# A change to a kernel

A Trainium2 kernel in Tile. Each change is traced through the code before it is run; then its result is given, and at the end why.

## The inputs

From the reference program:

~~~python
D_MODEL = 1024
BATCH = 1
SEQ = 1024
DEPTH = 2
DEC_BATCH = 1
DEC_SEQ = 32
PAST_LEN = 512
CHUNK = 64
Q_BLOCK = 128
MLA_HEADS = 4
MLA_NOPE = 64
MLA_ROPE = 32
MLA_V = 64
MLA_Q_LORA = 384
MLA_KV_LORA = 256
ROPE_THETA = 10000.0
GDN_HEADS = 4
GDN_DK = 128
GDN_DV = 128
CONV_W = 4
FOX_HEADS = 4
FOX_HD = 64
FOX_BIAS_INIT = 3.0
N_MEM = 256
MEM_HEADS = 4
MEM_HD = 128
D_FF = 4 * D_MODEL
ALPHA = (2 * DEPTH) ** 0.25
BETA = (8 * DEPTH) ** -0.25
LN_EPS = 1e-5
RMS_EPS = 1e-6
GDN_QK = GDN_HEADS * GDN_DK
GDN_V = GDN_HEADS * GDN_DV
GDN_CONV_DIM = 2 * GDN_QK + GDN_V
FOX_W = FOX_HEADS * FOX_HD
MLA_W = MLA_HEADS * MLA_V
MIX_WIDTH = MLA_W + GDN_V + FOX_W
MEM_W = MEM_HEADS * MEM_HD
IN_SPLITS = (MLA_Q_LORA, MLA_KV_LORA + MLA_ROPE, GDN_QK, GDN_QK, GDN_V, GDN_V, GDN_HEADS, GDN_HEADS,
             FOX_W, FOX_W, FOX_W, FOX_HEADS)
IN_DIM = sum(IN_SPLITS)
kernel_name = 'hybrid_streaming_encoder_step'
~~~

The reference program's inputs, by name, type and shape:

~~~text
x_prompt: float32 [1, 1024, 1024]
x_sample: float32 [1, 32, 1024]
cache_mla_ckv: float32 [2, 1, 512, 256]
cache_mla_kpe: float32 [2, 1, 512, 32]
cache_fox_k: float32 [2, 1, 512, 4, 64]
cache_fox_v: float32 [2, 1, 512, 4, 64]
cache_fox_logf: float32 [2, 1, 512, 4]
state_gdn: float32 [2, 1, 4, 128, 128]
state_gdn_conv: float32 [2, 1, 3, 1536]
cache_mem_k: float32 [2, 1, 256, 4, 128]
cache_mem_v: float32 [2, 1, 256, 4, 128]
mem_prompt: float32 [1, 256, 1024]
ln_in_g: float32 [1024]
ln_in_b: float32 [1024]
w_in: float32 [2, 1024, 3500]
qa_g: float32 [2, 384]
kva_g: float32 [2, 256]
w_uq: float32 [2, 384, 384]
w_ukv: float32 [2, 256, 512]
gdn_conv_w: float32 [2, 4, 1536]
gdn_a_log: float32 [2, 4]
gdn_dt_bias: float32 [2, 4]
gdn_norm_g: float32 [2, 128]
fox_bf: float32 [2, 4]
w_out: float32 [2, 1024, 1024]
w_xq: float32 [2, 1024, 512]
w_mk: float32 [2, 1024, 512]
w_mv: float32 [2, 1024, 512]
w_xo: float32 [2, 512, 1024]
w_ff1: float32 [2, 1024, 4096]
w_ff2: float32 [2, 4096, 1024]
ln_g: float32 [2, 3, 1024]
ln_b: float32 [2, 3, 1024]
~~~

## The kernel

This version passes the check below. Parts that the changes do not touch are left out, as marked.

~~~python
import math
from contextlib import ExitStack
import numpy as np
import concourse.bass as bass
import concourse.tile as tile
from concourse import mybir
F32 = mybir.dt.float32
F32R = mybir.dt.float32r
BF16 = mybir.dt.bfloat16
AF = mybir.ActivationFunctionType
ALU = mybir.AluOpType
AX = mybir.AxisListType
D = 1024
SEQ = 1024
NS = 32
T = SEQ + NS
PAST = 512
DEPTH = 2
NCH = 3
CW = T // NCH
CHUNKS = [(i * CW, CW) for i in range(NCH)]
ROW = 1062
H = 4
# ... lines 24 to 38 stand in the diff
        self.sb = ctx.enter_context(tc.tile_pool(name="sb", bufs=1))
        self.pp = ctx.enter_context(tc.tile_pool(name="pp", bufs=1, space=bass.MemoryType.PSUM))
# ... lines 41 to 47 stand in the diff
    def nm(self, s):
        self.n += 1
        return f"{s}_{self.n}"
    def tl(self, tag, shape, dt=F32, name="t", bufs=None):
        return self.sb.tile(list(shape), dt, tag=tag, bufs=bufs or self.BUFS[tag], name=self.nm(name))
    def col(self, name, n, bufs=1):
# ... lines 54 to 59 stand in the diff
        return self.dp.tile(shape, dt, name=self.nm(name), tag=name, bufs=2)
    def split(self, hi, lo, src, eng=None):
        self.nc.scalar.copy(hi, src)
        (eng or self.nc.vector).tensor_sub(lo, src, hi.bitcast(F32))
    def mm3(self, ps, lhs, rhs, first, last):
        mm = self.nc.tensor.matmul
        mm(ps, lhs[0], rhs[0], start=first, stop=False)
        mm(ps, lhs[0], rhs[1], start=False, stop=False)
        return mm(ps, lhs[1], rhs[0], start=False, stop=last)
    def unit(self, src, cols=1024, tags="ww"):
        lo, hi = (self.tl(t, [128, 1024], F32R, name="wu", bufs=8 if t == "w" else None) for t in tags)
        for c in range(0, cols, 512):
            raw = self.tl("ws", [128, 512], name="ws")
            self.nc.sync.dma_start(raw, src[:, c:c + 512])
            self.split(hi[:, c:c + 512], lo[:, c:c + 512], raw)
        return hi, lo
    def k3(self, u, nk):
        return [a.rearrange("p (k m) -> p k m", k=nk) for a in u]
    def rsqrt(self, out, x, eps, scale=1.0):
        self.nc.scalar.activation(out, x, AF.Ln, bias=eps, scale=scale)
        self.nc.scalar.activation(out, out, AF.Exp, scale=-0.5)
# ... lines 81 to 84 left out
        nc, I = self.nc, self.I
# ... lines 86 to 111 left out
    def layer_norm(self, Y, g, b, X, c, dst, pe="", n=4):
# ... lines 113 to 129 left out
        some = [(k // 4, slice(k % 4, k % 4 + n)) for k in range(0, 8, n)]
        wide = lambda x: x[:, None, :].to_broadcast([128, n, CW])
        for j, (i, kn) in enumerate(some):
            nc.vector.tensor_sub(Y[i][:, kn, cs], Y[i][:, kn, cs], wide(pm[:, :CW]))
            for k in range(n * j, n * j + n):
# ... lines 135 to 138 left out
                elif k:
# ... lines 140 to 145 left out
        for j, (i, kn) in enumerate(some):
            Yk = Y[i][:, kn, cs]
            nc.vector.tensor_mul(Yk, Yk, wide(rs))
            for k in range(n * j, n * j + n):
                if X is None and c == NCH - 1 and k % 2:
                    nc.vector.tensor_scalar(y(k), y(k), g[:, k:k + 1], b[:, k:k + 1], ALU.mult, ALU.add)
                else:
                    nc.scalar.activation(y(k), y(k), AF.Identity, bias=b[:, k:k + 1], scale=g[:, k:k + 1])
            if X is not None:
                hi, lo = (x[i][:, kn, cs] for x in X)
                self.split(hi, lo, Yk)
# ... lines 157 to 159 left out
    def new_x(self):
        return [[self.tl("u", [128, 4, ROW], F32R, name="X") for _ in range(2)] for _ in range(2)]
    def new_y(self, src, fill=True):
        Y = [self.tl("u", [128, 4, ROW], name="Y") for _ in range(2)]
        if fill:
            for c in range(NCH):
                self.fill_y(Y, src, c)
        return Y
    def fill_y(self, Y, src, c):
        cs = slice(c * CW, (c + 1) * CW)
        for i in range(2):
# ... lines 171 to 177 stand in the diff
            evict(c, ps[:, :CW])
    def xr(self, X):
        return lambda k, c: [x[k // 4][:, k % 4, c * CW:(c + 1) * CW] for x in X]
    def silu(self, y, n):
        nc = self.nc
        t = self.tl("x", [128, ROW], name="sg")[:, :n]
        nc.scalar.activation(t, y, AF.Exp, scale=-1.0)
        nc.scalar.activation(t, t, AF.Ln, bias=1.0)
        nc.scalar.activation(t, t, AF.Exp, scale=-1.0)
        nc.vector.tensor_mul(y, y, t)
    def gates(self, l, misc):
# ... lines 189 to 191 left out
        for t in range(NT + 1):
            n = 128 if t < NT else NS
            nc.tensor.transpose(pt[:n, 32 * t:32 * t + 32], misc[64:96, 128 * t:128 * t + n], self.ident[64:96, 64:96])
        tmp = self.tl("r", [128, 7, 108], name="gt")
# ... lines 196 to 200 left out
        nc.vector.tensor_copy(x3[:, 0:NT], pt3[:, 0:NT, 0:12])
        nc.vector.tensor_copy(x3[:NS, NT:], pt3[:NS, NT:, 0:12])
        b12 = self.prm[:, l * P_LAYER + P_B12:l * P_LAYER + P_B12 + 12]
        nc.vector.tensor_add(x3, x3, b12[:, None, :].to_broadcast([128, 9, 12]))
        nc.vector.scalar_tensor_tensor(ab, x, -1.0, x, ALU.mult, ALU.max)
        nc.scalar.activation(e, ab, AF.Exp, scale=-1.0)
# ... lines 207 to 217 left out
        nc.scalar.activation(b3, m3[:, :, 4:8], AF.Exp)
# ... lines 219 to 221 left out
        nc.gpsimd.dma_start(self.O["logf"][l, 0:SEQ].rearrange("(t p) h -> p t h", p=128), f3[:, 0:NT])
        nc.gpsimd.dma_start(self.O["logf"][l, SEQ:T], f3[:NS, NT])
        ea = S("ea", 4)
        nc.scalar.activation(ea, self.prm[:, l * P_LAYER + P_AL:l * P_LAYER + P_AL + 4], AF.Exp)
# ... lines 226 to 229 left out
        nc.vector.scalar_tensor_tensor(g3, g3, -1.0, ea[:, None, :].to_broadcast([128, 9, 4]), ALU.mult, ALU.mult)
# ... lines 231 to 242 left out
        nc.scalar.activation(eG, G, AF.Exp)
        nc.scalar.activation(eGL, GL, AF.Exp)
        nc.vector.tensor_sub(dk, GL, G)
        nc.scalar.activation(dk, dk, AF.Exp)
# ... lines 247 to 249 left out
        nc.scalar.copy(gr[:36], pr[:36, :128])
# ... lines 251 to 253 left out
    def gdn_proj(self, l, h, X, more=(), park=False):
        nc, I, O = self.nc, self.I, self.O
# ... lines 256 to 262 left out
        def conv(j):
            ct = 4 * j + h
            xp = xps[j]
            nc.gpsimd.dma_start(O["conv"][l, 0, ct], xp[:, 1024:1027])
            nc.gpsimd.dma_start(O["conv"][l, 1, ct], xp[:, 1059:1062])
            y = row(j)[:, :1059]
            cw = lambda i: self.par(l, P_CW, 4 * ct + i)
            nc.scalar.activation(y, xp[:, 0:1059], AF.Copy, scale=cw(0))
            for i in range(1, 4):
                nc.vector.scalar_tensor_tensor(y, xp[:, i:i + 1059], cw(i), y, ALU.mult, ALU.add)
# ... lines 273 to 275 left out
        def evict(j):
            def fn(c, ps):
# ... lines 278 to 280 left out
                nc.scalar.copy(xp[:, 3 + c0:3 + c0 + n], ps[:, :n])
# ... lines 282 to 284 left out
                if n < CW:
                    nc.scalar.copy(xp[:, 1030:1062], ps[:, n:])
            return fn
        if more:
            jobs = list(more)
            for j in range(3):
                xps.append(self.tl("xr"[j % 2], [128, ROW], name="xp"))
                jobs.append((self.k3(self.unit(I["w_in"][l, 4 * h + j]), 8), evict(j)))
            for c in range(NCH):
                for W, ev in jobs:
                    self.proj(W, self.xr(X), 8, ev, [c])
            for j in range(3):
                conv(j)
        else:
            for j in range(3):
                xps.append(self.tl("x", [128, ROW], name="xp"))
# ... lines 301 to 303 left out
        W = self.k3(self.unit(I["w_in"][l, 4 * h + 3]), 8)
        z = row(3)
        self.proj(W, self.xr(X), 8, lambda c, ps: nc.scalar.copy(z[:, c * CW:(c + 1) * CW], ps))
# ... lines 307 to 313 left out
        for j, n in enumerate((1059, 1059, 1059, T)):
# ... lines 315 to 331 left out
        ps = self.ps("s")
# ... lines 333 to 355 left out
        ps = lambda: self.ps("s")[:p, :32 * nt].rearrange("p (t n) -> p t n", t=nt)
# ... lines 357 to 360 left out
        py = ps()
# ... lines 362 to 364 left out
    def gdn_tri(self, h, gt, q, k):
        nc = self.nc
        Gb = self.tl("r", [128, NT, 128], name="Gb")
# ... lines 368 to 382 left out
    def gdn_inverse(self, Nt, beta):
# ... lines 384 to 386 left out
        W, pr, L = v(inv[:, 0:128], 8), v(inv[:, 128:256], 8), v(inv[:, 256:512], 16)
        R, TTw, T64 = v(inv[:, 0:256]), v(inv[:, 256:512]), v(inv[:, 512:1024])
        T, Z = T64[:, :, 0:32], T64[:, :, 32:64]
        TT, D, B = Nt, T, pr
# ... lines 391 to 417 left out
        py = self.level(Z, T, TTw, R, 4, NT)
# ... lines 419 to 460 left out
    def gdn_step(self, S, kT, qT, TT, Pt, kd, vs, eG, eGL, nb2, o, n, first=False):
# ... lines 462 to 488 left out
    def gdn_out(self, l, h, o, rq, z):
# ... lines 490 to 492 left out
        for t in range(NT):
            nc.scalar.activation(scr, o[:, t], AF.Square, scale=rq[:, t:t + 1], accum_out=ss[:, t:t + 1])
        f = self.col("of", 8, 2)
        self.rsqrt(f, ss, self.eps6, scale=1.0 / 128)
        nc.vector.tensor_mul(f, f, rq[:, :NT])
        for t in range(NT):
            nc.vector.tensor_scalar_mul(o[:, t], o[:, t], f[:, t:t + 1])
        for t in range(0, NT, 4):
# ... lines 501 to 503 left out
            for a in range(0, 512, 256):
                c0 = 128 * t + a
                b, raw = self.mix_tile("gq", 256)
                nc.vector.scalar_tensor_tensor(raw, pt[:, a:a + 256], self.par(l, P_GNG), z[:, c0:c0 + 256], ALU.mult, ALU.mult)
# ... lines 508 to 516 left out
    def gdn_head(self, l, h, gt, y):
        nc, O = self.nc, self.O
        q, k, v, z = (y[:, j] for j in range(4))
        if h < 2:
            for j, (a, c) in enumerate(((q, 1027), (k, 1027), (v, 1027), (z, SEQ))):
                nc.scalar.copy(self.samp[:, h, j], a[:, c:c + NS])
        Nt, Pt = self.gdn_tri(h, gt, q, k)
        TT, irk, nb2 = self.gdn_inverse(Nt, gt["beta"][:, :NT, h])
        cols = [128 * t for t in range(NT)]
        with self.tc.issue_after(self.last_inv):
            kd = self.token_major(self.tl("k", [128, NT, 128], name="kd"), k, cols, 128, gt["dk"][:, :, h])
            vs = self.token_major(v[:, :SEQ].rearrange("p (t n) -> p t n", t=NT), v, cols, 128, irk)
# ... lines 529 to 531 left out
        for t in range(NT):
            cs = slice(128 * t, 128 * t + 128)
            S = self.gdn_step(S, k[:, cs], q[:, cs], TT[:, t], Pt[:, t], kd[:, t], vs[:, t],
                              gt["eG"][:, t, h:h + 1], gt["eGL"][:, t, h:h + 1], nb2[:, t:t + 1], o[:, t], 128, first=t == 0)
        nc.gpsimd.dma_start(O["gdn"][l, 0, h], S)
        self.gdn_out(l, h, o, rq, z)
    def gdn_sample(self, l, gt):
        nc, I, O = self.nc, self.I, self.O
# ... lines 540 to 542 left out
        pss = self.ps("s")
        for j in range(2):
            for h in range(H):
                nc.tensor.matmul(pss[:n, 4 * j + h:4 * j + h + 1], sq[:, h, j], self.ones[:, 0:1], start=True, stop=True)
        ss = self.col("sssq", 8)
        nc.vector.memset(ss, 1.0)
        nc.vector.tensor_copy(ss[:n], pss[:n, 0:8])
        self.irk, self.nb2 = self.gdn_norms(ss[:, 4:8], gt["beta"][:, 8])
# ... lines 551 to 554 left out
        Gb, Nt, TT, W = (w[:, j] for j in range(4))
        nc.scalar.dma_start(Gb[:n], gt["gd"][None, 32:36, 0:n].to_broadcast([n, H, n]))
        for h in range(H):
            nc.vector.scalar_tensor_tensor(Gb[:n, h], Gb[:n, h], gt["G"][:n, 8, h:h + 1], self.Mg[:n, :n], ALU.subtract, ALU.min)
        nc.scalar.activation(Gb[:n], Gb[:n], AF.Exp)
# ... lines 560 to 564 left out
        for h in range(H):
            nc.vector.scalar_tensor_tensor(Nt[:n, h], pa[:n, h, 0], self.nb2[:n, h:h + 1], Gb[:n, h], ALU.mult, ALU.mult)
        nc.vector.tensor_mul(Gb[:n], pa[:n, :, 1], Gb[:n])
        x = self.tl("r", [128, 3, H, 32], name="sR")
        Z, R, T, TTw = x[:n, 0], x[:n, 1], x[:n, 2], W[:n]
        at = lambda a: a[:n, None, :].to_broadcast([n, H, 32])
# ... lines 571 to 573 left out
        for i in range(1, 5):
            nc.vector.tensor_mul(Z, Nt[:n], at(self.lev[:, i]))
            py = self.level(Z, T, TTw, R, 1, H)
            if i < 4:
                nc.scalar.copy(T, py)
            nc.vector.transpose(TTw if i < 4 else TT[:n], py)
        return TT, Gb
    def gdn_sample_step(self, l, gt, TT, Gb):
        nc, I, O = self.nc, self.I, self.O
# ... lines 583 to 592 left out
        for src, dst, sc in ((k, kd, lambda h: c(gt["dk"], h)), (v, vs, lambda h: self.irk[:n, h:h + 1])):
# ... lines 594 to 596 left out
            for h in hs:
                nc.scalar.activation(dst[:n, h], pt[:n, h], AF.Copy, scale=sc(h))
        yield
# ... lines 600 to 604 left out
        for h in hs:
            nc.vector.scalar_tensor_tensor(rr[:n, h], pk[:n, h], c(gt["eG"], h), vs[:n, h], ALU.mult, ALU.subtract)
            nc.scalar.activation(o[:n, h], pq[:n, h], AF.Copy, scale=c(gt["eG"], h))
        yield
        p2 = v4(self.ps("o"))
        for h in hs:
            nc.tensor.matmul(p2[:n, h], TT[:n, h], rr[:n, h], start=True, stop=True)
        for h in hs:
            nc.vector.tensor_scalar_mul(vr[:n, h], p2[:n, h], self.nb2[:n, h:h + 1])
        yield
# ... lines 615 to 617 left out
        for h in hs:
            nc.tensor.matmul(p4[:n, h], Gb[:n, h], vr[:n, h], start=True, stop=True)
        for h in hs:
            nc.vector.scalar_tensor_tensor(S[:, h], S[:, h], gt["eGL"][:, 8, h:h + 1], p3[:, h], ALU.mult, ALU.add)
        nc.gpsimd.dma_start(O["gdn"][l, 1].rearrange("h k v -> k h v"), S)
        nc.vector.tensor_add(o[:n], p4[:n], o[:n])
        ss, f = self.col("sss", 4), self.col("sof", 4)
        for h in hs:
            nc.scalar.activation(rr[:n, h], o[:n, h], AF.Square, scale=self.rq[:n, h:h + 1], accum_out=ss[:n, h:h + 1])
        self.rsqrt(f[:n], ss[:n], self.eps6[:n], scale=1.0 / 128)
# ... lines 628 to 630 left out
        yield
        pt = self.ps("t")
        for h in hs:
            nc.tensor.transpose(pt[:, n * h:n * h + n], o[:n, h], self.ident[:n, :n])
        b, raw = self.mix_tile("q", H * n)
        s3 = lambda a: a.rearrange("p (h n) -> p h n", h=H)
        nc.vector.scalar_tensor_tensor(s3(raw), s3(pt[:, :H * n]), self.par(l, P_GNG), z, ALU.mult, ALU.mult)
# ... lines 638 to 643 stand in the diff
        mx, sm, nm = (st[:, a:a + 4].rearrange("p (i h) -> p i h", i=2) for a in (0, 4, 8))
        nm = nm[:, 0]
        n = len(heads[0])
        pss = {}
# ... lines 648 to 654 stand in the diff
            nc.vector.tensor_max(mx[:, 0], mx[:, 0], mx[:, 1])
        nc.vector.tensor_scalar_mul(nm, mx[:, 0], -scale)
        Ps = []
        for h, pieces in enumerate(heads):
            P = self.tl("r", [128, ROW], name="P")
            k0 = 0
            for i, (nk, w, fn) in enumerate(pieces):
                nc.scalar.activation(P[:, k0:k0 + nk], pss[h, i][:, :nk], AF.Exp, bias=nm[:, h:h + 1], scale=scale,
                                     accum_out=sm[:, i, h:h + 1])
                k0 += nk
            Ps.append(P)
            self.later(None)
        if n > 1:
            nc.vector.tensor_add(sm[:, 0], sm[:, 0], sm[:, 1])
        r = self.tl("m", [128, 128], name="ri")
        nc.vector.reciprocal(sm[:, 1], sm[:, 0])
        nc.scalar.copy(r.rearrange("p (h d) -> p h d", h=2), sm[:, 1, :, None].to_broadcast([128, 2, 64]))
        self.later(lambda: self.attend_out(Ps, k0 // 128, r, V, tl, c0))
# ... lines 673 to 676 left out
    def attend_out(self, Ps, kts, r, V, tl, c0):
        nc, tc = self.nc, self.tc
        po = self.ps("o")
        with tc.issue_after(self.last_pv[-2]) if len(self.last_pv) > 1 else ExitStack():
            for k0 in range(0, kts, 2):
                ks = range(k0, min(k0 + 2, kts))
                pt = self.ps("s")
                PT = self.tl("x", [128, 2, 2, 128], name="PT")
                for k in ks:
                    for h in range(2):
                        c = 256 * (k - k0) + 128 * h
                        nc.tensor.transpose(pt[:, c:c + 128], Ps[h][:, 128 * k:128 * k + 128], self.ident)
                m = len(ks)
                nc.scalar.copy(PT[:, :m].rearrange("p i h n -> p (i h n)"), pt[:, :256 * m])
                for k in ks:
                    for h in range(2):
                        nc.tensor.matmul(po[64 * h:64 * h + 64, 0:128], V[k][:, 64 * h:64 * h + 64], PT[:, k - k0, h],
                                         start=k == 0, stop=k == kts - 1)
            mm = nc.tensor.transpose(po[:, 128:256], r, self.ident)
        self.last_pv.append(mm.ins)
        self.nmx += 1
        b, raw = self.mix_tile(("q", "ln", "q", "ln", "q")[self.nmx % 5], 128)
        nc.scalar.copy(raw, po[:, 0:128])
# ... lines 700 to 702 left out
        self.nc.tensor.matmul(ps, self.idb, m, start=False, stop=True)
    def attend_sample(self, kk, q, kn, K, Vn, Vp, mask, scale, tl0):
# ... lines 705 to 711 left out
        P = self.tl("k", [128, ROW], name="sP")
        if mask is not None:
            nc.vector.tensor_add(P[:, 0:n], s2[:, 0:n], mask)
            new = P[:, 0:n]
# ... lines 716 to 720 left out
        nc.vector.tensor_scalar(st[:, 3:4], st[:, 0:1], st[:, 1:2], -scale, ALU.max, ALU.mult)
        nc.scalar.activation(P[:, 512:1024], s1, AF.Exp, bias=st[:, 3:4], scale=scale, accum_out=st[:, 4:5])
        nc.scalar.activation(P[:, 0:n], new, AF.Exp, bias=st[:, 3:4], scale=scale, accum_out=st[:, 5:6])
        nc.vector.tensor_add(st[:, 6:7], st[:, 4:5], st[:, 5:6])
        nc.vector.reciprocal(st[:, 7:8], st[:, 6:7])
        nc.vector.tensor_scalar_mul(P[:, 0:n], P[:, 0:n], st[:, 7:8])
        nc.vector.tensor_scalar_mul(P[:, 512:1024], P[:, 512:1024], st[:, 7:8])
        PT = self.wt([128, 5, 128], "sPT")
        def transposed():
            pt = self.ps("s")
            p2 = self.ps("s")
            for t in range(4):
                nc.tensor.transpose(pt[:, 128 * t:128 * t + 128], P[:, 512 + 128 * t:640 + 128 * t], self.ident)
            nc.tensor.transpose(p2[:n, 0:128], P[:, 0:n], self.ident)
            nc.scalar.copy(PT[:, 0:4], pt)
            nc.vector.tensor_copy(PT[:n, 4], p2[:n, 0:128])
        def out():
# ... lines 738 to 746 left out
            nc.scalar.copy(raw.rearrange("p (a n) -> p a n", a=2), po[:, :, 0:n])
# ... lines 748 to 751 left out
    def rms_chunk(self, raw, n, g):
# ... lines 753 to 762 left out
        self.rsqrt(rs, pv[:, :CW], self.eps6, scale=D / (128.0 * n))
        for i in range(n):
            nc.vector.scalar_tensor_tensor(raw[:, i], raw[:, i], g[:, i:i + 1], rs, ALU.mult, ALU.mult)
# ... lines 766 to 771 left out
    def mla_lora(self, l, X):
        I, L0 = self.I, l * P_LAYER
# ... lines 774 to 779 left out
        for i0, n, g, up in ((20, 3, P_QAG, self.up_q), (23, 2, P_KVG, self.up_kv)):
            if n == 3:
                U = [self.raw_unit(I["w_uq"][l, hp], 768) for hp in range(2)]
            else:
                U = self.raw_unit(I["w_ukv"][l])
            W = [self.k3(self.unit(I["w_in"][l, i0 + i]), 8) for i in range(n)]
            for c in range(NCH):
                raw = self.tl("x", [128, 3, CW], name="lora")
                for i in range(n):
                    self.proj(W[i], self.xr(X), 8, lambda c, ps: self.nc.scalar.copy(raw[:, i], ps), [c])
# ... lines 790 to 797 left out
    def up_q(self, l, U, raw, c):
# ... lines 799 to 802 left out
        for h in range(H):
            W = U[h // 2][:, 384 * (h % 2):384 * (h % 2) + 384].rearrange("p (k m) -> p k m", k=3)
            ps = self.ps("w")
            for k in range(3):
                nc.tensor.matmul(ps[:, :CW], W[:, k], raw[:, k], start=k == 0, stop=k == 2)
            b = self.tl("x", [128, 2, CW], F32R, name="qf")
            hi, lo = b[:, 0], b[:, 1]
            u, f = hi.bitcast(F32), lo.bitcast(F32)
            nc.scalar.copy(f[0:64], ps[0:64, :CW])
# ... lines 812 to 816 left out
            self.split(hi[0:96], lo[0:96], f[0:96])
            nc.gpsimd.dma_start(self.mqd[h, :, :, cs], b[0:96].bitcast(F32))
    def up_kv(self, l, U, raw, c):
        nc, O = self.nc, self.O
        c0, n = c * CW, min(CW, SEQ - c * CW)
        nc.gpsimd.dma_start(O["ckv"][l].rearrange("(i p) t -> p i t", p=128)[:, :, c0:c0 + CW], raw[:, :2])
        wk, wv = (U[:, a:a + 512].rearrange("p (k m) -> p k m", k=2) for a in (0, 512))
        for hp in range(2):
            ps = self.ps("w")
            for k in range(2):
                nc.tensor.matmul(ps[:, :CW], wk[:, k, 128 * hp:128 * hp + 128], raw[:, k], start=k == 0, stop=k == 1)
            b = self.tl("x", [128, 2, CW], F32R, name="kb")
            nc.scalar.copy(b[:, 0, :n], ps[:, :n])
            nc.vector.tensor_sub(b[:, 1, :n], ps[:, :n], b[:, 0, :n].bitcast(F32))
            nc.gpsimd.dma_start(self.mkd[hp, :, :, c0:c0 + n], b[:, :, :n].bitcast(F32))
            if n < CW:
                for hh in range(2):
                    nc.scalar.copy(self.mks[0:64, 2 * hp + hh], ps[64 * hh:64 * hh + 64, n:CW])
                    nc.vector.tensor_copy(self.mks[64:96, 2 * hp + hh], self.kpen[64:96])
# ... lines 836 to 842 left out
            self.park_v(self.mvd[c0 + a:c0 + b], ps, m)
    def mla_past(self, l):
        nc, I = self.nc, self.I
        self.mkp = self.dram("mkp", [2, 128, PAST])
        self.mvp = self.dram("mvp", [PAST, 256])
        U = self.raw_unit(I["w_ukv"][l])
        wk, wv = (U[:, a:a + 512].rearrange("p (k m) -> p k m", k=2) for a in (0, 512))
# ... lines 850 to 856 stand in the diff
            nc.scalar.copy(f, ps)
# ... lines 858 to 864 stand in the diff
            nc.scalar.copy(f, ps[:, :256])
            nc.gpsimd.dma_start(self.mvp[128 * t:128 * t + 128], f)
            yield
    def kpe(self, l, misc):
        nc, I, O = self.nc, self.I, self.O
        tab = self.tl("r", [128, ROW], name="tab")
        nc.sync.dma_start(tab[0:64, :T], I["tab"][0:64])
# ... lines 872 to 877 left out
        nc.gpsimd.dma_start(O["kpe"][l], t[64:96, :T])
        self.kped = self.dram("kped", [32, 2, T])
        nc.scalar.copy(s[64:96, :T], t[64:96, :T])
# ... lines 881 to 886 left out
    def park_v(self, dst, ps, n=128):
        f = self.tl("q", [128, 256], name="vb")
        self.nc.scalar.copy(f[:n], ps[:n, :256])
        self.nc.gpsimd.dma_start(dst, f[:n])
        return f
    def load_v(self, src):
        V = [self.wt([128, 4, 256], "V") for _ in range(2)]
        for i, v in enumerate(V):
# ... lines 895 to 900 left out
    def mla_head(self, h):
        A = self.tl("u", [128, 4, ROW], F32R, name="mlaA")
        hr = slice(64 * (h % 2), 64 * (h % 2) + 64)
        self.nc.sync.dma_start(A[0:96, 0:2, :T].bitcast(F32), self.mqd[h])
        self.nc.sync.dma_start(A[0:64, 2:4, :SEQ].bitcast(F32), self.mkd[h // 2, hr])
        self.nc.sync.dma_start(A[64:96, 2:4, :T].bitcast(F32), self.kped)
        return A
    def mla_sample(self, l):
        nc, I = self.nc, self.I
        K = [self.wt([128, 2, 512], "mlaK") for _ in range(2)]
        for hp in range(2):
            nc.sync.dma_start(K[hp][0:64], self.mkp[hp].rearrange("(a p) n -> p a n", a=2))
            for hh in range(2):
                nc.sync.dma_start(K[hp][64:96, hh], I["kpe_past"][l])
        Vp = self.wt([128, 4, H, 64], "mlaVp")
        nc.sync.dma_start(Vp.rearrange("p t h d -> p t (h d)"), self.mvp.rearrange("(t p) d -> p t d", p=128))
        Vn = self.sample_v(self.mvd[SEQ:T], "mlaVn")
        return lambda: self.attend_sample(96, self.mqs, self.mks, lambda h: K[h // 2][0:96, h % 2], Vn, lambda i, h: Vp[:, i, h],
                                          None, 96.0 ** -0.5, 0)
    def mla_attend(self, hp, A, V, b):
        def scores(a, q0, lo, hi):
            w = max(hi - lo, 256)
            def fn(ps):
                diag = hi == q0 + 128
                self.mm3(ps, [a[0:96, i, q0:q0 + 128] for i in range(2)],
                         [a[0:96, 2 + i, lo:lo + w] for i in range(2)], True, not diag)
                if diag:
                    self.mask(ps[:, hi - lo - 128:hi - lo], self.mmla)
            return hi - lo, w, fn
        self.attend_pair(scores, A, V, 96.0 ** -0.5, hp, hp, b)
# ... lines 931 to 937 stand in the diff
        self.foxd = self.dram("foxd", [4, 128, 2, T])
        self.fsd = self.dram("fsd", [4, 128, NS])
        self.fvd = self.dram("fvd", [T, 256])
        for i in range(4):
            W = self.k3(self.unit(I["w_in"][l, 16 + i]), 8)
            def evict(c, ps):
                cs = slice(c * CW, (c + 1) * CW)
                b = self.tl("x", [128, 2, CW], F32R, name="fb")
                nc.scalar.copy(b[:, 0], ps)
                nc.vector.tensor_sub(b[:, 1], ps, b[:, 0].bitcast(F32))
                nc.gpsimd.dma_start(self.foxd[i, :, :, cs], b.bitcast(F32))
                if i < 2 and c < NCH - 1:
                    return
                f = self.tl("q", [128, CW], name="fqk")
                nc.scalar.copy(f, ps)
                if i >= 2:
                    nc.gpsimd.dma_start(O["fk"][l, 128 * (i - 2):128 * (i - 1), cs], f)
                if c == NCH - 1:
                    nc.gpsimd.dma_start(self.fsd[i], f[:, CW - NS:])
            for c in range(NCH):
                self.proj(W, self.xr(X), 8, evict, [c])
                yield
        us = [self.unit(I["w_fv"][l, i]) for i in range(2)]
# ... lines 961 to 967 stand in the diff
            v = self.park_v(self.fvd[c0:c0 + n], ps, n)
            nc.gpsimd.dma_start(O["fv"][l, c0:c0 + n], v[:n])
            yield
    def fox_cum(self, l, gt):
        nc, I = self.nc, self.I
        f3 = gt["logf"]
# ... lines 974 to 999 left out
        for i, sgn in enumerate((1.0, -1.0)):
# ... lines 1001 to 1006 left out
    def fox_head(self, h):
# ... lines 1008 to 1016 left out
        for i in range(2):
            ld(a[64:68, 2 * i + 1, :SEQ].rearrange("r (t n) -> r t n", t=NT),
               self.frsd[8 * h:8 * h + 8, i].rearrange("t r n -> r t n"))
        return a
    def fox_sample(self, l):
        nc, I, f = self.nc, self.I, self.frd
        ld = nc.sync.dma_start
        K = [self.wt([128, 2, 512], "foxK") for _ in range(2)]
        qs, ks = (self.tl("sqk", [128, H, NS], name="fqs") for _ in range(2))
        nc.vector.memset(qs[64:66], 1.0)
        nc.vector.memset(ks[64:66], 1.0)
        for hp in range(2):
            nc.vector.memset(K[hp][64:66], 1.0)
            for hh in range(2):
                h = 2 * hp + hh
                ld(K[hp][0:64, hh], I["fk_past"][l, hp, 64 * hh:64 * hh + 64])
                ld(K[hp][64:65, hh].rearrange("p (t n) -> p t n", n=128), f[None, 32 + 4 * h:36 + 4 * h, 1, 0:128])
        for x, a in enumerate((qs, ks)):
            for h in range(H):
                ld(a[0:64, h], self.fsd[2 * x + h // 2, 64 * (h % 2):64 * (h % 2) + 64])
            ld(a[65 - x:66 - x], f[None, 0:4, x, 128:160])
        Vp = self.wt([128, 4, H, 64], "foxVp")
        ld(Vp.rearrange("p t h d -> p t (h d)"), I["fv_past"][l].rearrange("(t p) d -> p t d", p=128))
        Vn = self.sample_v(self.fvd[SEQ:T], "foxVn")
        return lambda: self.attend_sample(66, qs, ks, lambda h: K[h // 2][0:66, h % 2], Vn, lambda i, h: Vp[:, i, h],
                                          self.cst[:, C_FXS:C_FXS + NS], 64.0 ** -0.5, 6)
    def fox_attend(self, hp, A, V, b):
        nc = self.nc
        def scores(a, q0, lo, hi):
            w = max(hi - lo, 256)
            def fn(ps):
                diag = hi == q0 + 128
                qc = slice(q0, q0 + 128)
                nc.tensor.matmul(ps, a[:, 0, qc], a[:, 2, lo:lo + w], start=True, stop=False)
                nc.tensor.matmul(ps, a[0:68, 1, qc], a[0:68, 3, lo:lo + w], start=False, stop=not diag)
                if diag:
                    self.mask(ps[:, hi - lo - 128:hi - lo], self.mfox)
            return hi - lo, w, fn
        self.attend_pair(scores, A, V, 64.0 ** -0.5, hp, 6 + hp, b)
    def add_proj(self, Y, units, nk, rhs, ms, chunks=range(NCH), first=True, order=None):
        nc = self.nc
        for m in ms:
            def evict(c, ps):
                y = Y[m // 4][:, m % 4, c * CW:(c + 1) * CW]
                if first:
                    nc.vector.scalar_tensor_tensor(y, y, ALPHA, ps, ALU.mult, ALU.add)
                else:
                    nc.vector.tensor_add(y, ps, y)
            self.proj(units[m], rhs, nk, evict, chunks, order)
    def pair_units(self, src):
        U = []
        for u in range(4):
# ... lines 1069 to 1088 stand in the diff
            b = self.tl("x", [128, 2, 256], F32R, name="mkv")
            self.split(b[:, 0], b[:, 1], f)
            nc.gpsimd.dma_start(self.kvd[l][:, h, 0:512], b.rearrange("p i n -> p (i n)").bitcast(F32))
# ... lines 1092 to 1108 stand in the diff
        P = self.tl("q", [128, 2, 256], name="mP")
        st = self.col("msm", 4, 4)
        mx, sm = st[:, 0:2], st[:, 2:4]
        ps = self.ps("w").rearrange("p (b n) -> p b n", b=2)
        for b in range(2):
            self.mm3(ps[:, b], [x[:, c + 128 * b:c + 128 * b + 128] for x in q], (KV[:, 0], KV[:, 1]), True, True)
        nc.vector.tensor_reduce(mx, ps, axis=AX.X, op=ALU.max)
        nc.vector.tensor_scalar_mul(mx, mx, -scale)
        for b in range(2):
            nc.scalar.activation(P[:, b], ps[:, b], AF.Exp, bias=mx[:, b:b + 1], scale=scale, accum_out=sm[:, b:b + 1])
        nc.vector.reciprocal(sm, sm)
        for b in range(2):
            nc.vector.tensor_scalar_mul(P[:, b], P[:, b], sm[:, b:b + 1])
        return P
    def mem_out(self, P, KV, out):
        nc = self.nc
        pt = self.ps("s")
        for t in range(2):
            for b in range(2):
                nc.tensor.transpose(pt[:, 256 * t + 128 * b:256 * t + 128 * b + 128], P[:, b, 128 * t:128 * t + 128], self.ident)
        PT = self.tl("x", [128, 512], name="mPT")
        nc.scalar.copy(PT, pt)
# ... lines 1131 to 1134 left out
        nc.scalar.copy(out[0], po[:, :256])
        nc.vector.tensor_sub(out[1], po[:, :256], out[0].bitcast(F32))
    def mem_sample(self, l, qs, out):
        nc, I = self.nc, self.I
        n = NS
        scale = 128.0 ** -0.5
        KV = self.tl("u", [128, H, 2, 256], name="KVs")
        nc.sync.dma_start(KV, I["mem_past"][l])
        ps = self.ps("w")
        for h in range(H):
            nc.tensor.matmul(ps[n * h:n * h + n, :256], qs[:, h], KV[:, h, 0], start=True, stop=True, tile_position=(0, n * h))
        P = self.tl("q", [128, 256], name="msP")
        st = self.col("ssm", 8, 2)
        nc.vector.reduce_max(st[:, 0:1], ps[:, :256], axis=AX.X)
        nc.vector.tensor_scalar_mul(st[:, 0:1], st[:, 0:1], -scale)
        nc.scalar.activation(P, ps[:, :256], AF.Exp, bias=st[:, 0:1], scale=scale, accum_out=st[:, 1:2])
        nc.vector.reciprocal(st[:, 1:2], st[:, 1:2])
        nc.vector.tensor_scalar_mul(P, P, st[:, 1:2])
        yield
        pt = self.ps("s")
        for t in range(2):
            nc.tensor.transpose(pt[:, 128 * t:128 * t + 128], P[:, 128 * t:128 * t + 128], self.ident)
        PT = self.tl("q", [128, 256], name="msPT")
        nc.scalar.copy(PT, pt[:, :256])
        yield
# ... lines 1160 to 1165 left out
        nc.scalar.copy(out[0], p3)
        nc.vector.tensor_sub(out[1], p3, out[0].bitcast(F32))
        yield
    def ffn(self, l, X, Y, norm):
        nc, I = self.nc, self.I
        ring = ("rr", "rr", "rr", "kx", "xx")
        n = 0
        for g in range(8):
            hid, evs = [], []
            for j in range(4):
                hh, hl = (self.tl(t, [128, ROW], F32R, name="hid") for t in ring[n % 5])
                n += 1
                hid.append((hh, hl))
# ... lines 1179 to 1184 left out
                if g == 0:
                    evs.append((self.k3(self.unit(I["w_ff1"][l, 4 * g + j]), 8), evict))
                else:
                    self.proj(self.k3(self.unit(I["w_ff1"][l, 4 * g + j]), 8), self.xr(X), 8, evict)
            if g == 0:
                for c in range(NCH):
                    for W, ev in evs:
                        self.proj(W, self.xr(X), 8, ev, [c])
# ... lines 1193 to 1197 left out
            else:
                U = self.pair_units(I["w_ff2"][l, g])
                for c in range(NCH):
                    self.add_proj(Y, U, 4, rhs, range(8), [c], first=False)
                    norm(c)
    def layer(self, l, X, xd, last):
        nc, I, O = self.nc, self.I, self.O
# ... lines 1205 to 1216 stand in the diff
        self.gdn_head(l, 0, gt, y)
        y = self.gdn_proj(l, 1, X)
        self.gdn_head(l, 1, gt, y)
        for h in (2, 3):
            y = self.gdn_proj(l, h, X, park=True)
# ... lines 1222 to 1258 stand in the diff
        def load(ks, c0, c1):
            cs = slice(c0 * CW, c1 * CW)
            for k in ks:
                for x in range(2):
                    nc.sync.dma_start(M[x][k // 4][:, k % 4, cs].bitcast(F32), self.mix[k, :, x, cs])
        def units(m0, m1):
            for m in range(m0, m1):
# ... lines 1266 to 1276 left out
        X = M
        xd = self.dram("xd", [128, 8, T])
        for c in range(NCH):
            self.add_proj(Y, U, 8, self.xr(M), range(8), [c], order=order)
            self.layer_norm(Y, *self.lnp(L0, 0), X, c, xd, ("","","")[c])
        U = [self.k3(self.unit(I["w_xq"][l, h]), 8) for h in range(H)]
        q = [[self.tl("rrrkrrrx"[4 * x + h], [128, ROW], F32R, name="xq") for x in range(2)] for h in range(H)]
        qs = self.tl("sqk", [128, H, NS], name="xqs")
        def evict(h):
            def fn(c, ps):
                cs = slice(c * CW, (c + 1) * CW)
                nc.scalar.copy(q[h][0][:, cs], ps)
                nc.vector.tensor_sub(q[h][1][:, cs], ps, q[h][0][:, cs].bitcast(F32))
                if c == NCH - 1:
                    nc.scalar.copy(qs[:, h], ps[:, CW - NS:])
# ... lines 1292 to 1299 left out
        M = [self.tl("u", [128, H, ROW], F32R, name="mo") for _ in range(2)]
        rest = self.mem_sample(l, qs, [x[:, :, SEQ:T] for x in M])
        Y = self.new_y(xd)
        for g in range(4):
            for h in range(H):
                P = self.mem_scores(q[h], kv[h], 256 * g)
                self.later(lambda P=P, h=h, g=g: self.mem_out(P, kv[h], [x[:, h, 256 * g:256 * g + 256] for x in M]))
                if g > 0:
                    next(rest, None)
        self.later(None)
        U = self.pair_units(I["w_xo"][l])
        X = [[M[x], self.tl("u", [128, 4, ROW], F32R, name="X")] for x in range(2)]
        for c in range(NCH):
            self.add_proj(Y, U, 4, lambda k, c: [x[:, k, c * CW:(c + 1) * CW] for x in M], range(8), [c])
            self.layer_norm(Y, *self.lnp(L0, 1), X, c, None, ("","","q")[c])
        Xn = None if last else self.new_x()
        xd = O["y"].rearrange("(k p) t -> p k t", p=128) if last else self.dram("xd", [128, 8, T])
# ... lines 1317 to 1321 left out
    def run(self):
        with self.tc.manual_schedule(engines={mybir.EngineType.SP}):
            self.consts()
            Y = self.new_y(self.I["xT"], True)
            X = self.new_x()
            xd = self.dram("xd", [128, 8, T])
            self.kvd = {}
            for c in range(NCH):
                self.layer_norm(Y, self.prm[:, P_ING:P_ING + 8], self.prm[:, P_INB:P_INB + 8], X, c, xd, ("sq", "s", "s")[c])
            for l in range(DEPTH):
                X, xd = self.layer(l, X, xd, l == DEPTH - 1)
_OUTS = dict(y=(D, T), ckv=(DEPTH, 256, T), kpe=(DEPTH, 32, T), fk=(DEPTH, 256, T), fv=(DEPTH, T, 256),
             logf=(DEPTH, T, H), gdn=(DEPTH, 2, H, 128, 128), conv=(DEPTH, 2, 12, 128, 3),
             mem_k=(DEPTH, H, 128, 256), mem_v=(DEPTH, 256, 512))
def _constants():
# ... lines 1337 to 1348 left out
    for m in (1, 2, 4, 8, 16):
        lev.append((r[:, None] // (2 * m) == r[None, :] // (2 * m)) & (r[:, None] // m < r[None, :] // m))
# ... lines 1351 to 1364 left out
def _layout(x):
    A = {k: np.asarray(v) for k, v in x.items()}
# ... lines 1367 to 1370 left out
    tok = np.concatenate([A["x_prompt"][0], A["x_sample"][0]], 0)
    out["xT"] = fm(tok.T)
    out["memT"] = fm(A["mem_prompt"][0].T)
# ... lines 1374 to 1389 left out
    L = range(DEPTH)
    w_in = A["w_in"]
# ... lines 1392 to 1397 left out
    out["w_uq"] = np.stack([mtiles(A["w_uq"][l], uq).reshape(2, 2, 128, 384).transpose(0, 2, 1, 3).reshape(2, 128, 768) for l in L])
    ukv = A["w_ukv"].reshape(DEPTH, 2, 128, H, 128)
# ... lines 1400 to 1424 left out
    mv = A["cache_mem_v"][:, 0].reshape(DEPTH, 2, 128, H, 128).transpose(0, 2, 3, 1, 4).reshape(DEPTH, 128, H, 256)
    out["mem_past"] = np.stack([mk, mv], 3)
    return {k: np.ascontiguousarray(v, dtype=np.float32) for k, v in out.items()}
def kernel(**inputs):
# ... lines 1429 to 1432 left out
    arrays, I, O = {}, {}, {}
    for name, a in _layout(inputs).items():
        arrays[f"in_{name}_dram"] = a
        I[name] = nc.dram_tensor(f"in_{name}_dram", a.shape, F32, kind="ExternalInput").ap()
    for name, shape in _OUTS.items():
        O[name] = nc.dram_tensor(f"out_{name}_dram", shape, F32, kind="ExternalOutput").ap()
# ... lines 1439 to 1456 left out
~~~

## The check

Each version is built for the chip and then run in the instruction-level simulator with its race detector on. The run must end, and the outputs must be finite and agree with the reference within bounds. A version can fail by a data race, a semaphore race, a deadlock, NaN or inf, wrong values, a read of memory that it has not written, or a refusal by the build. The simulator fills memory that was never written with NaN and refuses most reads of bytes that still belong to an earlier tile. Tile gives a tile its slot at its first write; tiles of one tag take their slots in the order in which the code first writes them, while other ready work may be reordered; a deadlock over slots is found when the kernel is built. The race detector takes semaphore waits and drains, with what follows from them, as order. Queue order serves between TensorE's matmuls and transposes, except in the row-tile case below; on another engine it does not order a compute instruction's write after an earlier compute instruction's read, whatever the distance. It also counts as data races, when nothing orders them, two engines on one PSUM bank and 32-partition quadrant, reads included; two matmuls from different row tiles of one tiling mode into one bank and quadrant; and two Pool instructions in which different Q7 cores both read or both write the same 16 partitions, the cores being counted from each operand's start partition. A wait on an engine's compute instruction covers its earlier compute instructions. Most reads of SBUF or PSUM bytes last written under another tensor's name are refused, padding included.

## Change 1, to the kernel above

~~~diff
--- before.py
+++ after.py
@@ -24,15 +24,10 @@
 NT = SEQ // 128
 ALPHA = (2 * DEPTH) ** 0.25
 NEG = -1e30
+SCORED = NT * (NT + 1) // 2
 P_LNG, P_LNB, P_QAG, P_KVG, P_CW, P_GNG, P_AL, P_B12, P_LAYER = 0, 24, 48, 51, 53, 101, 102, 106, 118
 P_ING, P_INB, P_N = 2 * P_LAYER, 2 * P_LAYER + 8, 2 * P_LAYER + 16
 C_ID, C_U, C_MG, C_EY1, C_FXS, C_HB, C_N = 0, 128, 256, 384, 416, 448, 450
-def weave(a, b, n):
-    for _ in a:
-        for _ in range(n):
-            next(b, None)
-    for _ in b:
-        pass
 class Net:
     def __init__(self, ctx, tc, I, O):
         self.tc, self.nc, self.I, self.O = tc, tc.nc, I, O
@@ -41,7 +36,8 @@
         self.dp = ctx.enter_context(tc.tile_pool(name="dp", bufs=1, space=bass.MemoryType.DRAM))
         self.n = 0
         self.last_pv = []
-        self.nsc = self.nmx = 0
+        self.nsc = self.nmx = self.npw = 0
+        self.pw = "w"
         self.todo = None
     BUFS = dict(u=6, r=6, k=1, x=4, q=3, gq=1, m=4, ln=2, S=3, sv=1, sqk=2, ws=2)
     PSUM = dict(w=3, s=2, t=1, o=2)
@@ -54,6 +50,9 @@
         return self.sb.tile([128, n], F32, tag="c_" + name, bufs=bufs, name=self.nm(name))
     def ps(self, tag):
         return self.pp.tile([128, 512], F32, tag=tag, bufs=self.PSUM[tag], name=self.nm("ps" + tag))
+    def psw(self):
+        self.npw += 1
+        return self.ps(self.pw[self.npw % len(self.pw)])
     def const(self, shape, dt, name):
         return self.sb.tile(shape, dt, tag=name, bufs=1, name=name)
     def dram(self, name, shape, dt=F32):
@@ -171,7 +170,7 @@
             self.nc.sync.dma_start(Y[i][:, :, cs], src[:, 4 * i:4 * i + 4, cs])
     def proj(self, W, rhs, nk, evict, chunks=range(NCH), order=None):
         for c in chunks:
-            ps = self.ps("w")
+            ps = self.psw()
             order = order or range(nk)
             for k in order:
                 self.mm3(ps[:, :CW], [a[:, k, :] for a in W], rhs(k, c), k == order[0], k == order[-1])
@@ -638,6 +637,20 @@
         self.split(b[:, 0, :H * n], b[:, 1, :H * n], raw)
         for h in hs:
             nc.scalar.dma_start(self.mix[2 + h, :, :, SEQ:T], b[:, :, n * h:n * h + n].bitcast(F32))
+    def fill(self, n, *gens):
+        def run():
+            done = 0
+            k = yield
+            for g in gens:
+                for _ in g:
+                    done += 1
+                    while done * 2 * SCORED >= n * k and k < 2 * SCORED:
+                        k = yield
+            while True:
+                yield
+        g = run()
+        next(g)
+        return g
     def attend(self, heads, V, scale, tl, c0):
         nc = self.nc
         st = self.col("sm", 16, 3)
@@ -648,7 +661,7 @@
         for h, pieces in enumerate(heads):
             for i, (nk, w, fn) in enumerate(pieces):
                 self.nsc += 1
-                ps = pss[h, i] = self.ps("wwwto"[self.nsc % 5])
+                ps = pss[h, i] = self.ps("w")
                 fn(ps[:, :w])
                 nc.vector.reduce_max(mx[:, i, h:h + 1], ps[:, :nk], axis=AX.X)
         if n > 1:
@@ -850,7 +863,7 @@
         raw = self.tl("x", [128, 2, 512], name="ckp")
         nc.sync.dma_start(raw, I["ckv_past"][l])
         for hp in range(2):
-            ps = self.ps("w")
+            ps = self.psw()
             for k in range(2):
                 nc.tensor.matmul(ps, wk[:, k, 128 * hp:128 * hp + 128], raw[:, k], start=k == 0, stop=k == 1)
             f = self.tl("q", [128, 512], name="kf")
@@ -858,7 +871,7 @@
             nc.gpsimd.dma_start(self.mkp[hp], f)
             yield
         for t in range(4):
-            ps = self.ps("w")
+            ps = self.psw()
             for k in range(2):
                 nc.tensor.matmul(ps[:, :256], raw[:, k, 128 * t:128 * t + 128], wv[:, k], start=k == 0, stop=k == 1)
             f = self.tl("q", [128, 256], name="vf")
@@ -931,7 +944,7 @@
     def attend_pair(self, scores, A, V, scale, hp, tl, b):
         ke = 128 * b + 128
         cut = (0, ke) if ke <= 512 else (0, ke // 2, ke)
-        heads = [[scores(a, 128 * b, lo, hi) for lo, hi in zip(cut, cut[1:])] for a in A[2 * hp:2 * hp + 2]]
+        heads = [[scores(a, 128 * b, lo, hi) for lo, hi in zip(cut, cut[1:])] for a in A]
         self.attend(heads, [V[t // 4][:, t % 4, 128 * hp:128 * hp + 128] for t in range(NT)], scale, tl, 128 * b)
     def fox_proj(self, l, X):
         nc, I, O = self.nc, self.I, self.O
@@ -961,7 +974,7 @@
         for t in range(NT + 1):
             n = 128 if t < NT else NS
             c0 = 128 * t
-            ps = self.ps("w")
+            ps = self.psw()
             for k in range(8):
                 w = [a[:, 256 * (k % 4):256 * (k % 4) + 256] for a in us[k // 4]]
                 self.mm3(ps[:n, :256], [x[k // 4][:, k % 4, c0:c0 + n] for x in X], w, k == 0, k == 7)
@@ -1069,20 +1082,16 @@
             a = [x.rearrange("p (m k n) -> p m k n", m=2, k=4) for x in self.unit(src[u])]
             U += [[x[:, i] for x in a] for i in range(2)]
         return U
-    def mem_load(self):
-        M = [self.tl("r", [128, 4, 256], name="ms") for _ in range(2)]
-        for i in range(2):
-            self.nc.sync.dma_start(M[i], self.I["memT"][:, 4 * i:4 * i + 4])
-        return M
-    def mem_kv(self, l, M):
+    def mem_kv(self, l):
         nc, I, O = self.nc, self.I, self.O
         self.kvd[l] = self.dp.tile([128, H, 768], F32, name=f"kvd_{l}", tag=f"kvd_{l}", bufs=1)
-        mt = lambda k: M[k // 4][:, k % 4]
+        M = self.tl("u", [128, 8, 256], name="ms")
+        nc.sync.dma_start(M, I["memT"])
         for h in range(H):
             W = self.raw_unit(I["w_mk"][l, h]).rearrange("p (k m) -> p k m", k=8)
-            ps = self.ps("w")
+            ps = self.psw()
             for k in range(8):
-                nc.tensor.matmul(ps[:, :256], W[:, k], mt(k), start=k == 0, stop=k == 7)
+                nc.tensor.matmul(ps[:, :256], W[:, k], M[:, k], start=k == 0, stop=k == 7)
             f = self.tl("q", [128, 256], name="mk")
             nc.scalar.copy(f, ps[:, :256])
             nc.gpsimd.dma_start(O["mem_k"][l, h], f)
@@ -1092,17 +1101,16 @@
             yield
         for i in range(2):
             W = [self.raw_unit(I["w_mv"][l, i, j]).rearrange("p (k m) -> p k m", k=4) for j in range(2)]
-            ps = self.ps("w").rearrange("p (t n) -> p t n", t=2)
             for t in range(2):
+                ps = self.psw()
                 for k in range(8):
-                    nc.tensor.matmul(ps[:, t], mt(k)[:, 128 * t:128 * t + 128], W[k // 4][:, k % 4], start=k == 0, stop=k == 7)
-            f = self.tl("q", [128, 2, 256], name="mv")
-            nc.scalar.copy(f, ps)
-            nc.gpsimd.dma_start(O["mem_v"][l, :, 256 * i:256 * i + 256].rearrange("(t p) n -> p t n", p=128), f)
-            for t in range(2):
+                    nc.tensor.matmul(ps[:, :256], M[:, k, 128 * t:128 * t + 128], W[k // 4][:, k % 4], start=k == 0, stop=k == 7)
+                f = self.tl("q", [128, 256], name="mv")
+                nc.scalar.copy(f, ps[:, :256])
+                nc.gpsimd.dma_start(O["mem_v"][l, 128 * t:128 * t + 128, 256 * i:256 * i + 256], f)
                 nc.gpsimd.dma_start(self.kvd[l][:, 2 * i:2 * i + 2, 512 + 128 * t:640 + 128 * t],
-                                    f[:, t].rearrange("p (h n) -> p h n", h=2))
-            yield
+                                    f.rearrange("p (h n) -> p h n", h=2))
+                yield
     def mem_scores(self, q, KV, c):
         nc = self.nc
         scale = 128.0 ** -0.5
@@ -1205,12 +1213,9 @@
         L0 = l * P_LAYER
         self.mix = self.dram("mix", [8, 128, 2, T])
         self.samp = self.tl("samp", [128, H, 4, NS], name="samp", bufs=1)
-        M = self.mem_load()
         W = self.k3(self.unit(I["w_misc"][l]), 8)
         misc = self.tl("x", [128, ROW], name="misc")
         y = self.gdn_proj(l, 0, X, [(W, lambda c, ps: nc.scalar.copy(misc[:, c * CW:(c + 1) * CW], ps))])
-        for _ in self.mem_kv(l, M):
-            pass
         gt = self.gates(l, misc)
         self.kpe(l, misc)
         self.fox_cum(l, gt)
@@ -1222,37 +1227,36 @@
             self.gdn_head(l, h, gt, y)
         TT, Gb = self.gdn_sample(l, gt)
         self.mla_lora(l, X)
-        weave(self.fox_proj(l, X), self.mla_past(l), 1)
+        self.pw = "to"
+        fill = self.fill(21 + 6, self.fox_proj(l, X), self.mla_past(l))
+        step = self.gdn_sample_step(l, gt, TT, Gb)
         Vm = self.load_v(self.mvd)
-        A = [self.mla_head(h) for h in range(H)]
-        ms = self.mla_sample(l)
-        step = self.gdn_sample_step(l, gt, TT, Gb)
         for hp in range(2):
-            rest = ()
+            A = [self.mla_head(2 * hp + i) for i in range(2)]
             for b in range(NT):
                 self.mla_attend(hp, A, Vm, b)
-                if hp == 1 and b == 1:
-                    rest = ms()
-                elif rest:
-                    rest[0]()
-                    rest = rest[1:]
+                fill.send(hp * SCORED + (b + 1) * (b + 2) // 2)
                 if hp and b > 1:
                     next(step, None)
         for _ in step:
             pass
         Vf = self.load_v(self.fvd)
+        ms = self.mla_sample(l)
         A = [self.fox_head(h) for h in range(H)]
-        fs = self.fox_sample(l)
-        rest = ()
+        fill = self.fill(8, self.mem_kv(l))
+        rest = ms()
         for hp in range(2):
             for b in range(NT):
-                self.fox_attend(hp, A, Vf, b)
-                if hp == 0 and b == 3:
+                self.fox_attend(hp, A[2 * hp:2 * hp + 2], Vf, b)
+                fill.send(hp * SCORED + (b + 1) * (b + 2) // 2)
+                if hp == 0 and b == 5:
+                    fs = self.fox_sample(l)
                     rest = fs()
                 elif rest:
                     rest[0]()
                     rest = rest[1:]
         self.later(None)
+        self.pw = "w"
         M = self.new_x()
         U = {}
         order = (2, 3, 4, 5, 0, 1, 6, 7)
~~~

### Trace

1. The diff, hunk by hunk.
 - Constants: `SCORED = NT*(NT+1)//2` = 36 is added and `weave` is removed.
 - `__init__`: `npw` and `pw = "w"` are added. `PSUM = dict(w=3, s=2, t=1, o=2)` is unchanged context.
 - `psw()` picks a PSUM tag from the letters of `self.pw`.
 - `proj` takes its bank from `psw`.
 - `fill` is a generator that paces other generators by the `k` sent to it.
 - `attend`: the score bank is now `self.ps("w")`, formerly `"wwwto"[self.nsc % 5]`.
 - `mla_past` (two places) and the V part of `fox_proj` use `psw`.
 - `attend_pair` iterates over all of `A`, so callers pass two heads.
 - `mem_load` is gone; `mem_kv` loads one `u` tile [128,8,256], takes its banks from `psw`, and its V part now yields per `t`.
 - `layer`: `mem_kv` moves into the FoX loop, `fox_proj` and `mla_past` move into the MLA loop, `mla_head` is called per pair, `mla_sample` moves after the MLA loop, `fox_sample` starts at `hp == 0 and b == 5`, and `pw` is "to" across both loops.

2. `SCORED` and `fill`. The two loops send `hp * SCORED + (b + 1) * (b + 2) // 2`: 1, 3, 6, ..., 36, 37, ..., 72. After `next(g)` the body stands at `k = yield`. With n = 27 and k = 1, one item gives done = 1 and 72 >= 27, so it yields. With k = 3, 72 >= 81 is false, so a second item runs, and 144 >= 81 yields. At k = 72 the test `k < 2 * SCORED` is false, so every remaining item runs, and the endless `yield` absorbs the end. Does 27 match the work? `fox_proj` yields 4*3 + 9 = 21 times and `mla_past` 2 + 4 = 6. For `mem_kv`, 4 + 2*2 = 8 matches `self.fill(8, ...)`. All work is emitted before the loops end, so `mkp`, `mvp`, `fvd` and `foxd` are written in the code before `mla_sample`, `load_v` and `fox_head` read them.

3. `psw`. With `pw = "to"`, `npw % 2` alternates `t` (one bank) and `o` (two banks). Each user fills its bank, evicts it and only then yields, so no filler bank is held across a yield. `attend_out` takes `po` from `o` and evicts it within one call. The visible `p2` in `gdn_sample_step` is read before its yield. Nothing circular arises among these users.

4. Score banks in `attend`. The lines are
 `ps = pss[h, i] = self.ps("w")`, `fn(ps[:, :w])`, `nc.vector.reduce_max(mx[:, i, h:h + 1], ps[:, :nk], axis=AX.X)`.
 How many of these tiles are live together? `attend_pair` has `cut = (0, ke) if ke <= 512 else (0, ke // 2, ke)`.
 - b = 0: ke = 128, one piece per head, two heads, two banks. Three exist.
 - b = 3: ke = 512, still two banks.
 - b = 4: ke = 640, cut = (0, 320, 640), two pieces per head and two heads, so four tiles: (0,0), (0,1), (1,0), (1,1).
 - b = 7: ke = 1024, again four.

5. When is a score tile released? Its last reader is `nc.scalar.activation(P[:, k0:k0 + nk], pss[h, i][:, :nk], AF.Exp, bias=nm[:, h:h + 1], ...)`. That instruction needs `nm`, written by `nc.vector.tensor_scalar_mul(nm, mx[:, 0], -scale)`, one instruction for both heads. It reads `mx[:, 0]` after `nc.vector.tensor_max(mx[:, 0], mx[:, 0], mx[:, 1])`, which also covers both heads. So even the Exp of head 0 follows the `reduce_max` of (1,1).

6. Can (1,1) get a bank at b = 4? Tag `w` has three. Suppose all earlier tiles are released: (0,0), (0,1) and (1,0) take the three. The first matmul of (1,1) needs a free `w` bank, which needs an Exp on one of those three. That Exp needs `nm`, which needs `tensor_max`, which needs the `reduce_max` of (1,1), which needs that matmul. This is a cycle. Does reordering break it? First writes within a tag keep code order, and the data edges through `mx` and `nm` are fixed, so no schedule escapes. Another release of `w` does not help, since all three banks belong to this same call.

7. Does the replaced code show the same demand? The cyclic string "wwwto" gives any four consecutive tiles at most three `w`, plus one or two from `t` and `o`, so four tiles fitted. The demand is old; the extra banks have been taken away. No printed line raises `w` from 3, and `ps` allocates `bufs=self.PSUM[tag]`.

8. The `u` ring. During the MLA loop X holds four and `A` two, six of six. The pair for hp = 1 waits on scores of hp = 0, which are emitted earlier. In the FoX loop `A` holds four and the memory tile is the fifth, 8192 bytes against the slot's 4*1062*4 = 16992. This place closes.

9. The `w` ring of SBUF, eight slots for the halves of `unit`. The helper `wt` is left out, so its tag cannot be formed here. In `fox_proj`, one pair at a time plus the four of `us` are emitted with their readers ahead of later claims. `sqk`: at b = 5 `fox_sample` takes two, after up to five calls of `rest`; the list that `attend_sample` returns is left out, so this stays undecided.

10. Operands. The new tiles are F32, `M` is loaded from SP by a plain DMA, and `f.rearrange("p (h n) -> p h n", h=2)` is 2*128 = 256 columns against `self.kvd[l][:, 2*i:2*i+2, ...]` of width 128. The memory V output slice is [128, 256]. Nothing here is illegal for its engine.

11. Weighing. The cycle of step 6 is met at the first MLA pair with b = 4 in layer 0, on every schedule, and slot deadlocks are found while building, before any run. The undecided `sqk` point ranks below it. The forecast is a deadlock over the PSUM slots of tag `w`.

Verdict before the run: it deadlocks (chance of passing: 3 in 100).

### Result

The version deadlocked.

~~~text
DeadlockException: Deadlock detected!
Tile fqs_1201_7264 (needed by I-7266, InstMemset from kernel.py::1039) is waiting for a slot of tag 'sqk' of pool 'sb' (bufs=2); all of that tag's slots are held by ks_631_4195, qs_630_4194.
Tile psw_828_5314 (needed by I-5315, InstMatmult from kernel.py::65) is waiting for a slot of tag 'w' of pool 'pp' (bufs=3); all of that tag's slots are held by psw_825_5298, psw_826_5303, psw_827_5309.
Tile mlaA_931_5946 (needed by I-5947, InstDMACopy from kernel.py::917) is waiting for a slot of tag 'u' of pool 'sb' (bufs=6); all of that tag's slots are held by X_4_96, X_5_97, X_6_98, X_7_99, mlaA_764_5003, mlaA_765_5007.
Tile wu_924_5879 (needed by I-5882, InstTensorCopy from kernel.py::61) is waiting for a slot of tag 'w' of pool 'sb' (bufs=8); all of that tag's slots are held by V_762_4999, V_763_5000, wu_859_5495, wu_860_5496, wu_888_5678, wu_889_5679, wu_919_5868, wu_920_5869.
Tile pst_892_5688 (needed by I-5689, InstMatmult from kernel.py::65) is waiting for a slot of tag 't' of pool 'pp' (bufs=1); all of that tag's slots are held by pst_866_5537.
If the tiles on a line above must be live at the same time, raise bufs= for their tag or give some of them another tag.
  line 1443, in kernel: with _tile.TileContext(nc) as tc:
~~~

## Trying a fix

Step 6 found it: `psw_828` is score tile (1,1) at b = 4, waiting for tag `w`, bufs=3, while `psw_825`, `psw_826` and `psw_827` hold it. The fourth piece needs a bank from another tag; `t` is outside `attend_out`, whose printed tags are `s` and `o`.

~~~diff
--- before.py
+++ after.py
@@ -662,5 +662,5 @@
             for i, (nk, w, fn) in enumerate(pieces):
                 self.nsc += 1
-                ps = pss[h, i] = self.ps("w")
+                ps = pss[h, i] = self.ps("t" if h and i else "w")
                 fn(ps[:, :w])
                 nc.vector.reduce_max(mx[:, i, h:h + 1], ps[:, :nk], axis=AX.X)
~~~

Each call now holds at most three `w` banks and one `t`. Fillers and the sample step claim `t` only between calls, after the Exp that frees it has been emitted, so code order never needs two. The total stays eight banks. What remains is a second fault that the first hid: `sqk` at b = 5, the eight SBUF `w` slots beside `mla_sample`, or a left-out line. The `sqk` readers are likely emitted inside `ms()`, so these weigh less. Chance of passing: 80 in 100.

The patched version passed the check.

The run confirms that the fourth score bank was the fault and that nothing it hid fails the check; the patched version was not run on a chip. The patch cures the fault. It gives up part of the change: from b = 4, piece (1,1) shares the single `t` bank with the fillers. Taking the `tensor_max` and `nm` per head would be another place to mend, since head 0's Exp would then not wait for piece (1,1). The `sqk` reading was a guess at left-out lines.

## Why change 1 failed

The rule comes from the code and the check's text: a slot is given at first write, in code order within a tag, so a tile waits for ever when the release of every holder depends on that tile's own write. The kernel before the change had the same joint `nm`, but `"wwwto"[self.nsc % 5]` put at least one of any four consecutive tiles in `t` or `o`.

On a chip. The build stops while the instructions are being ordered, so no program exists and nothing reaches a chip.

The trace in hindsight. Steps 4 to 6 decided it, and they hold, as does step 7's count of "wwwto".

Step 9 left two doubts over left-out lines. The message puts `V_762_4999` and `V_763_5000` in SBUF tag `w`, so the `wt` tile V does take that ring. The `sqk` doubt appears as a waiting line of its own in the message; the patched version leaves `sqk=2` and that order unchanged and passes, so it is no separate fault. Step 8's four `A` tiles in `u` for FoX rest on the left-out `fox_head`.

To carry over. When a change narrows the pool tags from which a loop takes its tiles, count at the largest trip the tiles claimed before the first release, and check whether that release depends, through a shared reduction, on a tile not yet given a slot.
